# A change to a kernel

A Trainium2 kernel in Tile for eight cores. Each change is traced through the code before it is run; then its result is given, and at the end why.

## The inputs

From the reference program:

~~~python
D_MODEL = 2048
BATCH = 1
SEQ = 256
DEPTH = 1
N_MEM = 256
WIDTH_A = D_MODEL
WIDTH_B = D_MODEL
MIX_WIDTH = WIDTH_A + WIDTH_B
HEAD_DIM = 128
N_HEADS_B = WIDTH_B // HEAD_DIM
CONV_WIDTH_A = 3
CONV_WIDTH_B = 4
LRU_C = 8.0
XATTN_HEADS = 4
XATTN_HEAD_DIM = D_MODEL // XATTN_HEADS
IN_COLS = 4 * WIDTH_A + 2 * WIDTH_B
RMS_EPS = 1e-6
kernel_name = "hymba_shortconv_rglru_memxattn"
_drawn_inputs = setup_float32
def setup_float32(seed: int = 0) -> dict:
    key = jax.random.key(0)
    ks = jax.random.split(key, 24)
    f32 = jnp.float32
    nrm = lambda k, shape, scale: jax.random.normal(k, shape, f32) * scale
    a_base = jax.random.uniform(ks[10], (DEPTH, WIDTH_B), f32, 0.9, 0.999)
    return {
        "x": nrm(ks[0], (BATCH, SEQ, D_MODEL), 1.0),
        "mem": nrm(ks[1], (BATCH, N_MEM, D_MODEL), 1.0),
        "norm_mix_g": 1.0 + nrm(ks[2], (DEPTH, D_MODEL), 0.02),
        "w_in": nrm(ks[3], (DEPTH, D_MODEL, IN_COLS), D_MODEL ** -0.5),
        "conv_a_w": nrm(ks[4], (DEPTH, CONV_WIDTH_A, WIDTH_A), CONV_WIDTH_A ** -0.5),
        "conv_a_b": nrm(ks[5], (DEPTH, WIDTH_A), 0.01),
        "conv_b_w": nrm(ks[6], (DEPTH, CONV_WIDTH_B, WIDTH_B), CONV_WIDTH_B ** -0.5),
        "conv_b_b": nrm(ks[7], (DEPTH, WIDTH_B), 0.01),
        "w_rgate": nrm(ks[8], (DEPTH, N_HEADS_B, HEAD_DIM, HEAD_DIM), HEAD_DIM ** -0.5),
        "b_rgate": nrm(ks[9], (DEPTH, WIDTH_B), 0.01),
        "w_igate": nrm(ks[11], (DEPTH, N_HEADS_B, HEAD_DIM, HEAD_DIM), HEAD_DIM ** -0.5),
        "b_igate": nrm(ks[12], (DEPTH, WIDTH_B), 0.01),
        "lru_lambda": jnp.log(a_base) - jnp.log1p(-a_base),
        "w_out": nrm(ks[13], (DEPTH, MIX_WIDTH, D_MODEL), MIX_WIDTH ** -0.5),
        "norm_x_g": 1.0 + nrm(ks[14], (DEPTH, D_MODEL), 0.02),
        "norm_mem_g": 1.0 + nrm(ks[15], (DEPTH, D_MODEL), 0.02),
        "w_q": nrm(ks[16], (DEPTH, D_MODEL, D_MODEL), D_MODEL ** -0.5),
        "w_kv": nrm(ks[17], (DEPTH, D_MODEL, 2 * D_MODEL), D_MODEL ** -0.5),
        "w_o": nrm(ks[18], (DEPTH, D_MODEL, D_MODEL), D_MODEL ** -0.5),
        "norm_f_g": 1.0 + nrm(ks[19], (D_MODEL,), 0.02),
    }
def setup_float32(seed=0):
    import zlib
    import numpy as np
    out = dict(_drawn_inputs(seed))
    spreads = {}
    factors = {'norm_mix_g': 3.364,
     'conv_a_b': 43.589,
     'conv_b_b': 57.664,
     'b_rgate': 64.0,
     'b_igate': 64.0,
     'norm_x_g': 28.575,
     'norm_mem_g': 27.149,
     'norm_f_g': 8.526}
    for name, (base, spread) in spreads.items():
        noise = np.random.default_rng([zlib.crc32(name.encode()), seed]).standard_normal(out[name].shape)
        drawn = base * np.exp(spread * noise) if base else spread * noise
        out[name] = __import__('jax').numpy.asarray(drawn.astype(out[name].dtype))
    for name, factor in factors.items():
        out[name] = (out[name] * factor).astype(out[name].dtype)
    return out
def setup_inputs():
    return {k: jnp.asarray(v).astype(jnp.bfloat16) for k, v in setup_float32(0).items()}
~~~

## The kernel

This version passes the check below.

~~~python
import concourse.bass as bass
from concourse import mybir
from concourse.replica_groups import get_cc_xor_peer_info
BF = mybir.dt.bfloat16
F16 = mybir.dt.float16
F32 = mybir.dt.float32
ACT = mybir.ActivationFunctionType
ALU = mybir.AluOpType
AX = mybir.AxisListType
ET = mybir.EngineType
ALL = ("core_a", "core_b", "hbm")
RG = [list(range(8))]
YS = 1.0 / 64.0
EPS = 1e-6
def input_shard_spec():
    return {
        "mem": (None, ALL, None),
        "conv_a_w": (None, None, ALL),
        "conv_a_b": (None, ALL),
        "conv_b_w": (None, None, ALL),
        "conv_b_b": (None, ALL),
        "w_rgate": (None, ALL, None, None),
        "b_rgate": (None, ALL),
        "w_igate": (None, ALL, None, None),
        "b_igate": (None, ALL),
        "lru_lambda": (None, ALL),
        "norm_x_g": (None, ALL),
        "w_q": (None, None, ALL),
        "w_o": (None, None, ALL),
        "norm_f_g": (ALL,),
    }
def kernel(tc, ins, outs):
    nc = tc.nc
    out = outs[0]
    V, S, G, T = nc.vector, nc.scalar, nc.gpsimd, nc.tensor
    with tc.sbuf_pool(name="sb", bufs=1) as sb, tc.sbuf_pool(name="wp", bufs=7) as wp, tc.tile_pool(
        name="ps", bufs=8, space=bass.MemoryType.PSUM
    ) as pp:
        def st(shape, dt, name):
            return sb.tile(shape, dt, name=name)
        def bank(shape, dt, name):
            return pp.tile(shape, dt, name=name, tag="bank")
        xt = sb.tile([128, 2, 2048], BF, name="xt", tag="x8")
        xT = sb.tile([128, 16, 256], F16, name="xT", tag="xT")
        xo = st([128, 2, 256], BF, "xo")
        memr = st([32, 2048], BF, "memr")
        mnr = st([32, 2048], F16, "mnr")
        mTs = st([128, 16, 32], F16, "mTs")
        mT = st([128, 8, 16, 32], F16, "mT")
        mc = st([128, 16, 8, 32], F16, "mc")
        wi = [wp.tile([128, 16, 256], BF, name="wi%d" % g, tag="w8") for g in range(6)]
        wo4 = st([128, 4, 2048], BF, "wout")
        wk = wp.tile([128, 16, 256], BF, name="wk", tag="w8")
        wq = wp.tile([128, 16, 256], BF, name="wq", tag="w8")
        wv = wp.tile([128, 16, 256], BF, name="wv", tag="w8")
        wo = wp.tile([128, 16, 256], BF, name="wo", tag="w8")
        rg = st([128, 2, 128], BF, "rgw")
        ig = st([128, 2, 128], BF, "igw")
        grow = st([16, 128], BF, "grow")
        mgrow = st([16, 128], BF, "mgrow")
        prow = st([48, 128], BF, "prow")
        gpr = st([128, 16], F32, "gpr")
        prm = st([128, 48], F32, "prm")
        gfb = st([128, 256], BF, "gfb")
        idb = st([128, 128], BF, "idb")
        idbs = st([128, 128], BF, "idbs")
        idh = st([128, 128], F16, "idh")
        idf = st([128, 128], F32, "idf")
        onf = st([128, 128], F32, "onf")
        one = st([128, 1], F32, "one")
        eps1 = st([128, 1], F32, "eps1")
        eps2 = st([128, 1], F32, "eps2")
        warm = st([128, 512], BF, "warm")
        ra = [st([128, 8, 256], F16, "ra%d" % t) for t in range(2)]
        rh = [st([128, 8, 2, 128], F16, "rh%d" % t) for t in range(2)]
        rs = [st([128, 8, 1], F32, "rs%d" % t) for t in range(2)]
        rp = [st([128, 2, 128], F16, "rp%d" % t) for t in range(2)]
        rk = st([128, 2, 256], F16, "rk")
        ro0 = [st([128, 8, 128], F16, "ro0%d" % j) for j in range(2)]
        ro1 = st([128, 8, 2, 128], F16, "ro1")
        rf = [st([128, 8, 130], F32, "rf%d" % t) for t in range(2)]
        shared = [mT[:]] + [b[:] for b in ra + rh + rs + rp + ro0 + rf + [rk, ro1]]
        cc_cm = tc.collective(replica_groups=RG, shared_outs=shared, sems=15)
        cc = cc_cm.__enter__()
        ms_cm = tc.manual_schedule(engines={ET.PE, ET.Activation, ET.DVE, ET.Pool, ET.SP})
        ms_cm.__enter__()
        G.memset(warm[:], 0.0)
        V.memset(onf[:], 1.0)
        G.affine_select(out=idf[:], in_=onf[:], compare_op=ALU.is_equal, fill=0.0, base=0,
                        pattern=[[-1, 128]], channel_multiplier=1)
        V.memset(one[:], 1.0)
        oneb = st([128, 1], BF, "oneb")
        V.memset(oneb[:], 1.0)
        V.memset(eps1[:], EPS)
        tiny = st([128, 1], F32, "tiny")
        V.memset(tiny[:], 1e-30)
        V.memset(eps2[:], EPS * YS * YS)
        V.tensor_copy(idb[:], idf[:])
        V.tensor_copy(idh[:], idf[:])
        V.tensor_scalar(idbs[:], idf[:], YS, None, ALU.mult)
        xbp = st([128, 2, 260], F32, "xbp")
        V.memset(xbp[:, :, 0:4], 0.0)
        cvp = st([128, 2, 260], F32, "cvp")
        V.memset(cvp[:, :, 0:4], 0.0)
        x0 = ins["x"][0].rearrange("(t p) d -> p t d", p=128)
        def xload(eng, c):
            eng.dma_start(out=xt[:, :, c * 512 : c * 512 + 512], in_=x0[:, :, c * 512 : c * 512 + 512])
        xload(nc.sync, 0)
        nc.sync.dma_start(out=grow[:], in_=ins["norm_mix_g"].rearrange("a (j p) -> (a j) p", p=128))
        xload(nc.sync, 1)
        xload(nc.sync, 2)
        S.preload_act_table_set("natural_log_exp_and_others")
        pida = S.partition_id()
        for c in range(0, 12, 4):
            if c == 8:
                xload(S, 3)
            S.dma_start(
                out=wi[0][:, c : c + 4, :],
                in_=ins["w_in"][0, c * 128 : c * 128 + 512, bass.ds(pida * 256 + 2048 * 4, 256)].rearrange(
                    "(k p) c -> p k c", p=128))
        PR = {}
        row = 0
        for name, n in (
            ("lru_lambda", 2), ("conv_b_w", 8), ("conv_b_b", 2), ("b_rgate", 2), ("b_igate", 2),
            ("conv_a_w", 6), ("conv_a_b", 2), ("norm_x_g", 2),
        ):
            PR[name] = row
            G.dma_start(
                out=prow[row : row + n, :],
                in_=ins[name].rearrange("a k (j p) -> (a k j) p", p=128)
                if len(ins[name].shape) == 3
                else ins[name].rearrange("a (j p) -> (a j) p", p=128),
            )
            row += n
        NP = row
        pid = nc.sync.partition_id()
        GO = [4, 5, 3, 2, 0, 1]
        chain = []
        def thr(ins_, depth=3):
            if len(chain) >= depth:
                tc.add_manual_dep(ins_.ins, chain[-depth].ins.name,
                                  mybir.DependencyInfo(mybir.DependencyClass.Sync, mybir.DependencyReason.DATA),
                                  reason="load window")
            chain.append(ins_)
            return ins_
        def after(ins_, trig):
            tc.add_manual_dep(ins_.ins, trig.ins.name,
                              mybir.DependencyInfo(mybir.DependencyClass.Sync, mybir.DependencyReason.DATA),
                              reason="send first")
        def wload(dst, src, c, step):
            return thr(nc.sync.dma_start(
                out=dst[:, c : c + step, :],
                in_=src[c * 128 : (c + step) * 128, :].rearrange("(k p) c -> p k c", p=128),
            ))
        def win(g):
            return ins["w_in"][0, :, bass.ds(pid * 256 + 2048 * g, 256)]
        wload(wi[0], win(GO[0]), 12, 4)
        for c in range(0, 16, 4):
            wload(wi[1], win(GO[1]), c, 4)
            if c == 4:
                nc.sync.dma_start(out=memr[:], in_=ins["mem"][0])
        nc.sync.dma_start(out=mgrow[:], in_=ins["norm_mem_g"].rearrange("a (j p) -> (a j) p", p=128))
        nc.sync.dma_start(out=rg[:], in_=ins["w_rgate"][0].rearrange("h i j -> i h j"))
        nc.sync.dma_start(out=ig[:], in_=ins["w_igate"][0].rearrange("h i j -> i h j"))
        for i in range(2, 6):
            for c in range(0, 16, 8):
                wload(wi[i], win(GO[i]), c, 8)
        xr = ins["x"][0, :, bass.ds(pid * 256, 256)]
        nc.sync.dma_start(out=xo[:], in_=xr.rearrange("(t p) d -> p t d", p=128))
        for h in (1, 0):
            for k in range(2):
                thr(nc.sync.dma_start(
                    out=wo4[:, 2 * h + k, :],
                    in_=ins["w_out"][0, bass.ds(pid * 256 + 2048 * h + 128 * k, 128), :],
                ))
        for c in (0, 8):
            wload(wk, ins["w_kv"][0, :, bass.ds(pid * 256, 256)], c, 8)
        nc.sync.dma_start(out=gfb[:], in_=ins["norm_f_g"].rearrange("(o d) -> o d", o=1).to_broadcast([128, 256]))
        def col(name, k=0, j=0, n=1):
            r = PR[name] + 2 * k + j
            return prm[:, r : r + n]
        wb = bank([128, 512], F32, "warmb")
        for i in range(3):
            T.matmul(wb[:], warm[:, 0:128], warm[:], start=i == 0, stop=i == 2)
        b0 = bank([128, 256], F32, "pj0a")
        b1 = bank([128, 256], F32, "pj0b")
        sq8 = st([128, 2, 4], F32, "sq8")
        junk = st([128, 512], BF, "junk")
        def proj0(c):
            for k in range(4 * c, 4 * c + 4):
                T.matmul(b0[:], wi[0][:, k, 0:128], xT[:, k, :], start=k == 0, stop=k == 15)
                T.matmul(b1[:], wi[0][:, k, 128:256], xT[:, k, :], start=k == 0, stop=k == 15)
        pps = bank([128, 48], BF, "pps")
        ssq = st([128, 2], F32, "ssq")
        lam = prm[:, PR["lru_lambda"] : PR["lru_lambda"] + 2]
        sp = st([128, 8], F32, "sp")
        for c in range(4):
            tps = {}
            for k in range(4 * c, 4 * c + 4):
                tps[k] = bank([128, 256], BF, "tp")
                for t in range(2):
                    T.transpose(tps[k][:, t * 128 : t * 128 + 128], xt[:, t, k * 128 : k * 128 + 128], idb[:])
            if c == 0:
                gps = bank([128, 16], BF, "gps")
                T.transpose(gps[:], grow[:], idb[:16, :16])
                V.tensor_copy(gpr[:], gps[:])
            for t in range(2):
                S.activation(junk[:], xt[:, t, c * 512 : c * 512 + 512], ACT.Square, accum_out=sq8[:, t, c : c + 1])
            for k in range(4 * c, 4 * c + 4):
                V.tensor_scalar(xT[:, k, :], tps[k][:], gpr[:, k : k + 1], None, ALU.mult)
            if c:
                proj0(c - 1)
        V.tensor_reduce(ssq[:], sq8[:], AX.X, ALU.add)
        def rsqrt(dst, src, eps, n):
            tmp = st([n, dst.shape[1]], F32, "rt%d" % nc.next_id())
            S.activation(tmp[:], src, ACT.Ln, scale=1.0 / 2048.0, bias=eps[:n, :])
            S.activation(dst, tmp[:], ACT.Exp, scale=-0.5)
        rx = st([128, 2], F32, "rx")
        rsqrt(rx[:], ssq[:], eps1, 128)
        msq = st([32, 4], F32, "msq")
        for c in range(4):
            S.activation(junk[:32, :], memr[:, c * 512 : c * 512 + 512], ACT.Square, accum_out=msq[:, c : c + 1])
        proj0(3)
        rbp = bank([128, 256], F32, "rbp")
        dgs = []
        for t in range(2):
            dg = st([128, 128], F32, "dg%d" % t)
            V.tensor_scalar(dg[:], idf[:], rx[:, t : t + 1], None, ALU.mult)
            dgs.append(dg)
        def pmm(b, i, j, ks):
            for k in ks:
                T.matmul(b, wi[i][:, k, j * 128 : j * 128 + 128], xT[:, k, :], start=k == 0, stop=k == 15)
        for t in range(2):
            T.matmul(rbp[:, t * 128 : t * 128 + 128], onf[:], dgs[t][:], start=True, stop=True)
        T.transpose(pps[:, :NP], prow[:NP, :], idb[:NP, :NP])
        g0 = bank([128, 256], F32, "pj1a")
        g1 = bank([128, 256], F32, "pj1b")
        for c in range(0, 16, 4):
            pmm(g0[:], 1, 0, range(c, c + 4))
            pmm(g1[:], 1, 1, range(c, c + 4))
        rb = st([128, 1, 256], F32, "rb")
        V.tensor_copy(rb[:, 0, :], rbp[:])
        V.tensor_copy(prm[:, :NP], pps[:, :NP])
        rbB = rb[:].to_broadcast([128, 2, 256])
        V.tensor_tensor(xbp[:, 0, 4:260], b0[:], rb[:, 0, :], ALU.mult)
        V.tensor_tensor(xbp[:, 1, 4:260], b1[:], rb[:, 0, :], ALU.mult)
        def proj(i):
            b = bank([128, 2, 256], F32, "pj%d" % i)
            for j in range(2):
                pmm(b[:, j, :], i, j, range(16))
            return b
        def gather(dst, src, sem, pat):
            inc = cc.remote_dma_broadcast_einops(dst, src, remote_sem=cc.sems[sem], repeat=pat)
            trig = cc.last_trigger
            cc.wait_inc(cc.sems[sem], inc, acquire=[dst])
            return trig
        xc = st([128, 2, 256], F32, "xc")
        xch = st([128, 2, 256], F16, "xch")
        for j in range(2):
            S.activation(xc[:, j, :], xbp[:, j, 1:257], ACT.Identity, scale=col("conv_b_w", 0, j), bias=col("conv_b_b", 0, j))
        mss = st([32, 1], F32, "mss")
        V.tensor_reduce(mss[:], msq[:], AX.X, ALU.add)
        V.tensor_scalar(sp[:, 0:2], lam, -1.0, None, ALU.mult)
        V.tensor_tensor(sp[:, 2:4], sp[:, 0:2], lam, ALU.min)
        S.activation(sp[:, 4:6], sp[:, 2:4], ACT.Exp)
        S.activation(sp[:, 6:8], sp[:, 4:6], ACT.Ln, bias=one[:])
        mrs = st([32, 1], F32, "mrs")
        rsqrt(mrs[:], mss[:], eps1, 32)
        S.preload_act_table_set("exp_and_others")
        for k in range(1, 4):
            for j in range(2):
                V.scalar_tensor_tensor(xc[:, j, :], xbp[:, j, 1 + k : 257 + k], col("conv_b_w", k, j), xc[:, j, :], ALU.mult, ALU.add)
        for j in range(2):
            S.copy(xch[:, j, :], xc[:, j, :])
        gbn = st([128, 2, 256], F32, "gbn")
        V.tensor_tensor(gbn[:, 0, :], g0[:], rb[:, 0, :], ALU.mult)
        V.tensor_tensor(gbn[:, 1, :], g1[:], rb[:, 0, :], ALU.mult)
        V.tensor_scalar(sp[:, 0:2], sp[:, 0:2], 0.0, None, ALU.max)
        kc = st([128, 4], F32, "kc")
        spv = st([128, 2], F32, "spv")
        V.tensor_tensor(spv[:], sp[:, 0:2], sp[:, 6:8], ALU.add)
        V.tensor_scalar(kc[:, 0:2], spv[:], -4.0, None, ALU.mult)
        V.tensor_scalar(kc[:, 2:4], spv[:], 2.0, None, ALU.mult)
        hb = st([128, 4], F32, "hb")
        V.tensor_scalar(hb[:], col("b_rgate", 0, 0, 4), 0.5, None, ALU.mult)
        V.tensor_scalar(mnr[:], memr[:], mrs[:], None, ALU.mult)
        tr = st([128, 2, 256], F32, "tr")
        ti = st([128, 2, 256], F32, "ti")
        gp0 = bank([128, 256], F32, "pj2a")
        gp1 = bank([128, 256], F32, "pj2b")
        pmm(gp0[:], 2, 0, range(16))
        for w, o, hbc in ((rg, tr, 0), (ig, ti, 2)):
            gpb = bank([128, 2, 256], F32, "gate%d" % hbc)
            for j in range(2):
                T.matmul(gpb[:, j, :], w[:, j, :], xch[:, j, :], start=True, stop=True)
            for j in range(2):
                S.activation(o[:, j, :], gpb[:, j, :], ACT.Tanh, scale=0.5, bias=hb[:, hbc + j : hbc + j + 1])
        pmm(gp1[:], 2, 1, range(16))
        av = st([128, 2, 256], F32, "av")
        th = st([128, 2, 256], F32, "th")
        for j in range(2):
            S.activation(th[:, j, :], tr[:, j, :], ACT.Tanh, scale=kc[:, 2 + j : 3 + j], bias=kc[:, 2 + j : 3 + j])
        for j in range(2):
            S.activation(av[:, j, :], tr[:, j, :], ACT.Exp, scale=kc[:, j : j + 1], bias=kc[:, j : j + 1])
        tgb = st([128, 2, 256], F32, "tgb")
        S.activation(tgb[:], gbn[:], ACT.Tanh, scale=0.5)
        u = ti
        V.scalar_tensor_tensor(u[:], ti[:], 1.0, xc[:], ALU.add, ALU.mult)
        sg = tgb
        V.scalar_tensor_tensor(sg[:], tgb[:], 1.0, gbn[:], ALU.add, ALU.mult)
        rb2 = st([128, 1, 256], F32, "rb2")
        V.tensor_tensor(rb2[:], rb[:], rb[:], ALU.mult)
        rb2B = rb2[:].to_broadcast([128, 2, 256])
        gn = st([128, 2, 256], F32, "gn")
        V.tensor_tensor(gn[:, 0, :], gp0[:], rb[:, 0, :], ALU.mult)
        V.tensor_tensor(gn[:, 1, :], gp1[:], rb[:, 0, :], ALU.mult)
        tg = st([128, 2, 256], F32, "tg")
        S.activation(tg[:], gn[:], ACT.Tanh, scale=0.5)
        S.preload_act_table_set("natural_log_exp_and_others")
        S.activation(th[:], th[:], ACT.Ln, bias=tiny[:])
        S.activation(th[:], th[:], ACT.Exp, scale=0.5)
        V.scalar_tensor_tensor(gn[:], tg[:], 1.0, gn[:], ALU.add, ALU.mult)
        V.tensor_tensor(gn[:], gn[:], rbB, ALU.mult)
        cp = proj(3)
        mtp = bank([128, 16, 32], F16, "mtp")
        for k in range(16):
            T.transpose(mtp[:, k, :], mnr[:, k * 128 : k * 128 + 128], idh[:32, :32])
        gmp = bank([128, 16], BF, "gmp")
        T.transpose(gmp[:], mgrow[:], idb[:16, :16])
        gmr = st([128, 16], F32, "gmr")
        V.tensor_copy(gmr[:], gmp[:])
        gm = gmr[:].unsqueeze(2).to_broadcast([128, 16, 32])
        cs = st([128, 2, 256], F32, "cs")
        V.tensor_tensor(cs[:], cp[:], rb2B, ALU.mult)
        V.tensor_tensor(mTs[:], mtp[:], gm, ALU.mult)
        gather(mT[:], mTs[:], 0, "R p k i -> S p R k i")
        V.scalar_tensor_tensor(th[:], av[:], 1.0, th[:], ALU.add, ALU.mult)
        V.tensor_tensor(u[:, :, 1:256], u[:, :, 1:256], th[:, :, 1:256], ALU.mult)
        hh = tr
        for j in range(2):
            V.tensor_tensor_scan(hh[:, j, :], av[:, j, :], u[:, j, :], 0.0, ALU.mult, ALU.add)
        yb = st([128, 2, 256], F16, "yb")
        V.scalar_tensor_tensor(yb[:], hh[:], YS * 0.25, sg[:], ALU.mult, ALU.mult)
        vp = proj(4)
        V.tensor_tensor(cvp[:, :, 4:260], vp[:], cs[:], ALU.mult)
        bp = proj(5)
        ca = st([128, 2, 256], F32, "ca")
        for j in range(2):
            V.tensor_scalar(ca[:, j, :], cvp[:, j, 2:258], col("conv_a_w", 0, j), col("conv_a_b", 0, j), ALU.mult, ALU.add)
        for k in range(1, 3):
            for j in range(2):
                V.scalar_tensor_tensor(ca[:, j, :], cvp[:, j, 2 + k : 258 + k], col("conv_a_w", k, j), ca[:, j, :], ALU.mult, ALU.add)
        V.scalar_tensor_tensor(ca[:], ca[:], YS * 0.5, gn[:], ALU.mult, ALU.mult)
        ya = st([128, 2, 256], F16, "ya")
        for t in range(2):
            ts = slice(t * 128, t * 128 + 128)
            V.tensor_tensor(ya[:, :, ts], bp[:, :, ts], ca[:, :, ts], ALU.mult)
        mf = mc[:].rearrange("p k r i -> p k (r i)")
        pht = sb.tile([128, 2, 8, 256], F16, name="pht", tag="xT")
        def wout(t):
            ts = slice(t * 128, t * 128 + 128)
            cols = ((0, 512), (512, 1024), (1024, 1536), (1536, 1792), (1792, 2048))
            bs = [bank([128, b - a], F32, "wb%d_%d" % (t, n)) for n, (a, b) in enumerate(cols)]
            yk = ((yb, 0, 2), (yb, 1, 3), (ya, 0, 0), (ya, 1, 1))
            def mm(n, i):
                y, j, kk = yk[i]
                T.matmul(bs[n][:], y[:, j, ts], wo4[:, kk, cols[n][0] : cols[n][1]], start=i == 0, stop=i == 3)
            if t == 0:
                for i in range(2):
                    for n in range(5):
                        mm(n, i)
            pf = pht[:, t].rearrange("p a b -> p (a b)")
            for n in range(5):
                for i in range(2 if t == 0 else 0, 4):
                    mm(n, i)
                o = pf[:, cols[n][0] : cols[n][1]]
                ev = V.tensor_copy(o, bs[n][:]) if n in (1, 3) else S.copy(o, bs[n][:])
            inc = cc.remote_dma_broadcast_einops(
                ra[t][:], pht[:, t], remote_sem=cc.sems[1 + t], rearrange="R p S f -> S p R f")
            cc.wait_inc(cc.sems[1 + t], inc, acquire=[ra[t][:]])
            return ev
        hg = [st([128, 2, 128], F16, "hg%d" % t) for t in range(2)]
        hs = [st([128, 2, 128], F16, "hs%d" % t) for t in range(2)]
        hq = [st([128, 2, 128], BF, "hq%d" % t) for t in range(2)]
        ssl = [st([128, 1], F32, "ssl%d" % t) for t in range(2)]
        def hsum(t):
            bs = [bank([128, 128], F32, "hb%d_%d" % (t, dt)) for dt in range(2)]
            for dt in range(2):
                ds = slice(dt * 128, dt * 128 + 128)
                T.matmul(bs[dt][:], xo[:, t, ds], idbs[:], start=True, stop=False)
                for r in range(8):
                    T.matmul(bs[dt][:], ra[t][:, r, ds], idh[:], start=False, stop=r == 7)
                ev = V.tensor_scalar(hg[t][:, dt, :], bs[dt][:], col("norm_x_g", 0, dt), None, ALU.mult)
            gather(rh[t][:], hg[t][:], 3 + t, "R p k i -> S p R k i")
            for dt in range(2):
                S.activation(hq[t][:, dt, :], bs[dt][:], ACT.Square)
                S.copy(hs[t][:, dt, :], bs[dt][:])
            return ev
        def hss(t):
            sp_ = bank([128, 1], F32, "ss%d" % t)
            for dt in range(2):
                T.matmul(sp_[:], hq[t][:, dt, :], oneb[:], start=dt == 0, stop=dt == 1)
            V.tensor_copy(ssl[t][:], sp_[:])
            gather(rs[t][:], ssl[t][:], 5 + t, "R p i -> S p R i")
        K16 = st([128, 2, 256], F16, "K16")
        V16 = st([128, 2, 256], F16, "V16")
        def kproj(j):
            b = bank([128, 256], F32, "kp%d" % j)
            for k in range(16):
                T.matmul(b[:], wk[:, k, j * 128 : j * 128 + 128], mT[:, :, k, :], start=k == 0, stop=k == 15)
            S.copy(K16[:, j, :], b[:])
        vb = {}
        def vproj(m, ks=range(16)):
            if ks[0] == 0:
                vb[m] = bank([128, 256], F32, "vp%d" % m)
            for k in ks:
                T.matmul(vb[m][:], mf[:, k, m * 128 : m * 128 + 128], wv[:, k, :], start=k == 0, stop=k == 15)
            if ks[-1] == 15:
                S.copy(V16[:, m, :], vb[m][:])
        def vproj1(j):
            b = bank([128, 128], F32, "vq%d" % j)
            js = slice(j * 128, j * 128 + 128)
            for k in range(16):
                T.matmul(b[:], mf[:, k, 128:256], wv[:, k, js], start=k == 0, stop=k == 15)
            S.copy(V16[:, 1, js], b[:])
        q16 = [st([128, 2, 128], F16, "q%d" % t) for t in range(2)]
        sc = [st([128, 1], F32, "sc%d" % t) for t in range(2)]
        def qproj(t, j):
            b = bank([128, 128], F32, "qb%d%d" % (t, j))
            for k in range(16):
                T.matmul(b[:], wq[:, k, j * 128 : j * 128 + 128], rh[t][:, k // 2, k % 2, :], start=k == 0, stop=k == 15)
            return V.tensor_copy(q16[t][:, j, :], b[:])
        def to_peer(dst, src, sem):
            for arm in tc.SwitchCoreId([ET.Pool], n=128):
                peer = get_cc_xor_peer_info(arm.logical, 1)
                cc.remote_dma(dst, src, remote_sem=cc.sems[sem], pid=peer.peer_pid,
                              routing_id=peer.peer_routing_id, dma_engine_mask=peer.peer_dma_mask)
            cc.wait_inc(cc.sems[sem], 16, acquire=[dst])
        sbk = {}
        def score_own(t):
            s = sbk[t] = bank([128, 256], F32, "sb%d" % t)
            for j in range(2):
                T.matmul(s[:], q16[t][:, j, :], K16[:, j, :], start=j == 0, stop=False)
        def score_peer(t):
            s = sbk[t]
            for j in range(2):
                T.matmul(s[:], rp[t][:, j, :], rk[:, j, :], start=False, stop=j == 1)
        def scale(t):
            ss = st([128, 1], F32, "sst%d" % t)
            V.tensor_reduce(ss[:], rs[t][:].rearrange("p r o -> p (r o)"), AX.X, ALU.add)
            rsqrt(sc[t][:], ss[:], eps2, 128)
            V.tensor_scalar(sc[t][:], sc[t][:], 512 ** -0.5, None, ALU.mult)
        o16 = [st([128, 2, 128], F16, "o%d" % t) for t in range(2)]
        p16 = [st([128, 256], F16, "p16_%d" % t) for t in range(2)]
        sm = [st([128, 1], F32, "sm%d" % t) for t in range(2)]
        dr = [st([128, 128], F16, "dr%d" % t) for t in range(2)]
        def soft(t):
            mx = st([128, 1], F32, "mx%d" % t)
            V.reduce_max(mx[:], sbk[t][:], AX.X)
            nb = st([128, 1], F32, "nb%d" % t)
            V.scalar_tensor_tensor(nb[:], mx[:], -1.0, sc[t][:], ALU.mult, ALU.mult)
            S.activation(p16[t][:], sbk[t][:], ACT.Exp, scale=sc[t][:], bias=nb[:], accum_out=sm[t][:])
            V.reciprocal(sm[t][:], sm[t][:])
            V.tensor_scalar(dr[t][:], idh[:], sm[t][:], None, ALU.mult)
        pTs = [st([128, 2, 128], F16, "pTs%d" % t) for t in range(2)]
        def pt_(t):
            for m in range(2):
                b = bank([128, 128], F32, "pT%d%d" % (t, m))
                T.matmul(b[:], p16[t][:, m * 128 : m * 128 + 128], dr[t][:], start=True, stop=True)
                if m:
                    S.copy(pTs[t][:, m, :], b[:])
                else:
                    V.tensor_copy(pTs[t][:, m, :], b[:])
        def pv(t, j):
            ob = bank([128, 128], F32, "ob%d%d" % (t, j))
            for m in range(2):
                T.matmul(ob[:], V16[:, m, j * 128 : j * 128 + 128], pTs[t][:, m, :], start=m == 0, stop=m == 1)
            if j:
                S.activation(o16[t][:, j, :], ob[:], ACT.Copy, scale=YS)
            else:
                V.tensor_scalar(o16[t][:, j, :], ob[:], YS, None, ALU.mult)
            if t == 0:
                gather(ro0[j][:], o16[t][:, j, :], (9, 14)[j], "R p i -> S p R i")
            elif j:
                gather(ro1[:], o16[t][:], 10, "R p k i -> S p R k i")
        ots = sb.tile([128, 2, 8, 256], BF, name="ots", tag="x8")
        def oproj(t):
            bs = [bank([128, 128], F32, "of%d_%d" % (t, dt)) for dt in range(2)]
            for dt in range(2):
                T.matmul(bs[dt][:], hs[t][:, dt, :], idh[:], start=True, stop=False)
            if t == 0:
                wm = bank([128, 512], F32, "warm2")
                for i in range(4):
                    T.matmul(wm[:], warm[:, 0:128], warm[:], start=i == 0, stop=i == 3)
            if t == 0:
                for k in range(8):
                    for dt in range(2):
                        T.matmul(bs[dt][:], ro0[0][:, k, :], wo[:, 2 * k, dt * 128 : dt * 128 + 128], start=False, stop=False)
            for dt in range(2):
                ds = slice(dt * 128, dt * 128 + 128)
                if t == 0:
                    for k in range(8):
                        T.matmul(bs[dt][:], ro0[1][:, k, :], wo[:, 2 * k + 1, ds], start=False, stop=k == 7)
                else:
                    for k in range(16):
                        T.matmul(bs[dt][:], ro1[:, k // 2, k % 2, :], wo[:, k, ds], start=False, stop=k == 15)
                fj = st([128, 128], BF, "fj%d%d" % (t, dt))
                V.tensor_tensor(rf[t][:, 0, 2 + 64 * dt : 66 + 64 * dt].bitcast(F16), bs[dt][:], gfb[:, ds], ALU.mult)
                S.activation(fj[:], bs[dt][:], ACT.Square, accum_out=rf[t][:, 0, dt : dt + 1])
            n = sum(bin(get_cc_xor_peer_info(0, r).peer_dma_mask).count("1") for r in range(1, 8))
            for arm in tc.SwitchCoreId([ET.Pool], n=128):
                r = arm.logical % 8
                if r == 0:
                    cc.wait_inc(cc.sems[11 + t], n, acquire=[rf[t][:, 1:8, :]])
                else:
                    peer = get_cc_xor_peer_info(arm.logical, r)
                    cc.remote_dma(rf[t][:, r, :], rf[t][:, 0, :], remote_sem=cc.sems[11 + t], pid=peer.peer_pid,
                                  routing_id=peer.peer_routing_id, dma_engine_mask=peer.peer_dma_mask)
        def final(t):
            tot = st([128, 1], F32, "tot%d" % t)
            V.tensor_reduce(tot[:], rf[t][:, :, 0:2], AX.XY, ALU.add)
            rr = st([128, 1], F32, "rr%d" % t)
            rsqrt(rr[:], tot[:], eps2, 128)
            for a in (0, 4):
                V.tensor_scalar(ots[:, t, a : a + 3, :], rf[t][:, a : a + 3, 2:130].bitcast(F16), rr[:], None, ALU.mult)
                S.activation(ots[:, t, a + 3 : a + 4, :], rf[t][:, a + 3 : a + 4, 2:130].bitcast(F16), ACT.Copy, scale=rr[:])
                nc.sync.dma_start(
                    out=out[0, t * 128 : t * 128 + 128, a * 256 : a * 256 + 1024],
                    in_=ots[:, t, a : a + 4].rearrange("p r f -> p (r f)"))
        for c in (0,):
            wload(wq, ins["w_q"][0], c, 8)
        e_r0 = wout(0)
        after(wload(wq, ins["w_q"][0], 8, 8), e_r0)
        for k in range(0, 16, 4):
            V.tensor_copy(mc[:, k : k + 4, :, :], mT[:, :, k : k + 4, :].rearrange("p r k i -> p k r i"))
        wout(1)
        wvs = ins["w_kv"][0, :, bass.ds(pid * 256 + 2048, 256)]
        e_h0 = hsum(0)
        for t in range(2):
            V.memset(rf[t][:], 0.0)
        after(wload(wv, wvs, 0, 8), e_h0)
        kproj(0)
        e_h1 = hsum(1)
        after(wload(wv, wvs, 8, 8), e_h1)
        hss(0)
        kproj(1)
        to_peer(rk[:], K16[:], 13)
        hss(1)
        qproj(0, 0)
        e_q0 = qproj(0, 1)
        to_peer(rp[0][:], q16[0][:], 7)
        after(wload(wo, ins["w_o"][0], 0, 4), e_q0)
        scale(0)
        qproj(1, 0)
        e_q1 = qproj(1, 1)
        to_peer(rp[1][:], q16[1][:], 8)
        for c in range(4, 16, 4):
            after(wload(wo, ins["w_o"][0], c, 4), e_q1)
        scale(1)
        score_own(0)
        vproj(0, range(8))
        score_peer(0)
        soft(0)
        vproj(0, range(8, 16))
        score_own(1)
        score_peer(1)
        soft(1)
        vproj1(0)
        pt_(0)
        vproj1(1)
        pt_(1)
        pv(0, 0)
        pv(0, 1)
        pv(1, 0)
        pv(1, 1)
        oproj(0)
        oproj(1)
        final(0)
        final(1)
        ms_cm.__exit__(None, None, None)
        cc_cm.__exit__(None, None, None)
~~~

## The check

Each version is built for the chip and then run in the instruction-level simulator with its race detector on. The run must end, and the outputs must be finite and agree with the reference within bounds. A version can fail by a data race, a semaphore race, a deadlock, NaN or inf, wrong values, a read of memory that it has not written, or a refusal by the build. The simulator fills memory that was never written with NaN and refuses most reads of bytes that still belong to an earlier tile. Tile gives a tile its slot at its first write; tiles of one tag take their slots in the order in which the code first writes them, while other ready work may be reordered; a deadlock over slots is found when the kernel is built.

## Change 1, to the kernel above

~~~diff
--- before.py
+++ after.py
@@ -73,13 +73,13 @@
         warm = st([128, 512], BF, "warm")
         ra = [st([128, 8, 256], F16, "ra%d" % t) for t in range(2)]
         rh = [st([128, 8, 2, 128], F16, "rh%d" % t) for t in range(2)]
-        rs = [st([128, 8, 1], F32, "rs%d" % t) for t in range(2)]
+        rs = st([128, 8, 2], F32, "rs")
         rp = [st([128, 2, 128], F16, "rp%d" % t) for t in range(2)]
         rk = st([128, 2, 256], F16, "rk")
         ro0 = [st([128, 8, 128], F16, "ro0%d" % j) for j in range(2)]
-        ro1 = st([128, 8, 2, 128], F16, "ro1")
+        ro1 = [st([128, 8, 128], F16, "ro1%d" % j) for j in range(2)]
         rf = [st([128, 8, 130], F32, "rf%d" % t) for t in range(2)]
-        shared = [mT[:]] + [b[:] for b in ra + rh + rs + rp + ro0 + rf + [rk, ro1]]
+        shared = [mT[:]] + [b[:] for b in ra + rh + rp + ro0 + ro1 + rf + [rk, rs]]
         cc_cm = tc.collective(replica_groups=RG, shared_outs=shared, sems=15)
         cc = cc_cm.__enter__()
         ms_cm = tc.manual_schedule(engines={ET.PE, ET.Activation, ET.DVE, ET.Pool, ET.SP})
@@ -132,6 +132,8 @@
                 else ins[name].rearrange("a (j p) -> (a j) p", p=128),
             )
             row += n
+        for t in range(2):
+            G.memset(rf[t][:], 0.0)
         NP = row
         pid = nc.sync.partition_id()
         GO = [4, 5, 3, 2, 0, 1]
@@ -218,26 +220,29 @@
         rx = st([128, 2], F32, "rx")
         rsqrt(rx[:], ssq[:], eps1, 128)
         msq = st([32, 4], F32, "msq")
-        for c in range(4):
-            S.activation(junk[:32, :], memr[:, c * 512 : c * 512 + 512], ACT.Square, accum_out=msq[:, c : c + 1])
+        def memsq(cs):
+            for c in cs:
+                S.activation(junk[:32, :], memr[:, c * 512 : c * 512 + 512], ACT.Square, accum_out=msq[:, c : c + 1])
+        memsq((0, 1))
         proj0(3)
+        def pmm(b, i, j, ks):
+            for k in ks:
+                T.matmul(b, wi[i][:, k, j * 128 : j * 128 + 128], xT[:, k, :], start=k == 0, stop=k == 15)
+        g0 = bank([128, 256], F32, "pj1a")
+        g1 = bank([128, 256], F32, "pj1b")
         rbp = bank([128, 256], F32, "rbp")
         dgs = []
         for t in range(2):
             dg = st([128, 128], F32, "dg%d" % t)
             V.tensor_scalar(dg[:], idf[:], rx[:, t : t + 1], None, ALU.mult)
             dgs.append(dg)
-        def pmm(b, i, j, ks):
-            for k in ks:
-                T.matmul(b, wi[i][:, k, j * 128 : j * 128 + 128], xT[:, k, :], start=k == 0, stop=k == 15)
-        for t in range(2):
-            T.matmul(rbp[:, t * 128 : t * 128 + 128], onf[:], dgs[t][:], start=True, stop=True)
-        T.transpose(pps[:, :NP], prow[:NP, :], idb[:NP, :NP])
-        g0 = bank([128, 256], F32, "pj1a")
-        g1 = bank([128, 256], F32, "pj1b")
         for c in range(0, 16, 4):
             pmm(g0[:], 1, 0, range(c, c + 4))
             pmm(g1[:], 1, 1, range(c, c + 4))
+            if c == 0:
+                for t in range(2):
+                    T.matmul(rbp[:, t * 128 : t * 128 + 128], onf[:], dgs[t][:], start=True, stop=True)
+                T.transpose(pps[:, :NP], prow[:NP, :], idb[:NP, :NP])
         rb = st([128, 1, 256], F32, "rb")
         V.tensor_copy(rb[:, 0, :], rbp[:])
         V.tensor_copy(prm[:, :NP], pps[:, :NP])
@@ -258,14 +263,10 @@
         xch = st([128, 2, 256], F16, "xch")
         for j in range(2):
             S.activation(xc[:, j, :], xbp[:, j, 1:257], ACT.Identity, scale=col("conv_b_w", 0, j), bias=col("conv_b_b", 0, j))
-        mss = st([32, 1], F32, "mss")
-        V.tensor_reduce(mss[:], msq[:], AX.X, ALU.add)
         V.tensor_scalar(sp[:, 0:2], lam, -1.0, None, ALU.mult)
         V.tensor_tensor(sp[:, 2:4], sp[:, 0:2], lam, ALU.min)
         S.activation(sp[:, 4:6], sp[:, 2:4], ACT.Exp)
         S.activation(sp[:, 6:8], sp[:, 4:6], ACT.Ln, bias=one[:])
-        mrs = st([32, 1], F32, "mrs")
-        rsqrt(mrs[:], mss[:], eps1, 32)
         S.preload_act_table_set("exp_and_others")
         for k in range(1, 4):
             for j in range(2):
@@ -283,7 +284,6 @@
         V.tensor_scalar(kc[:, 2:4], spv[:], 2.0, None, ALU.mult)
         hb = st([128, 4], F32, "hb")
         V.tensor_scalar(hb[:], col("b_rgate", 0, 0, 4), 0.5, None, ALU.mult)
-        V.tensor_scalar(mnr[:], memr[:], mrs[:], None, ALU.mult)
         tr = st([128, 2, 256], F32, "tr")
         ti = st([128, 2, 256], F32, "ti")
         gp0 = bank([128, 256], F32, "pj2a")
@@ -304,6 +304,8 @@
             S.activation(av[:, j, :], tr[:, j, :], ACT.Exp, scale=kc[:, j : j + 1], bias=kc[:, j : j + 1])
         tgb = st([128, 2, 256], F32, "tgb")
         S.activation(tgb[:], gbn[:], ACT.Tanh, scale=0.5)
+        memsq((2, 3))
+        mss = st([32, 1], F32, "mss")
         u = ti
         V.scalar_tensor_tensor(u[:], ti[:], 1.0, xc[:], ALU.add, ALU.mult)
         sg = tgb
@@ -312,6 +314,7 @@
         V.tensor_tensor(rb2[:], rb[:], rb[:], ALU.mult)
         rb2B = rb2[:].to_broadcast([128, 2, 256])
         gn = st([128, 2, 256], F32, "gn")
+        V.tensor_reduce(mss[:], msq[:], AX.X, ALU.add)
         V.tensor_tensor(gn[:, 0, :], gp0[:], rb[:, 0, :], ALU.mult)
         V.tensor_tensor(gn[:, 1, :], gp1[:], rb[:, 0, :], ALU.mult)
         tg = st([128, 2, 256], F32, "tg")
@@ -319,9 +322,22 @@
         S.preload_act_table_set("natural_log_exp_and_others")
         S.activation(th[:], th[:], ACT.Ln, bias=tiny[:])
         S.activation(th[:], th[:], ACT.Exp, scale=0.5)
+        mrs = st([32, 1], F32, "mrs")
+        rsqrt(mrs[:], mss[:], eps1, 32)
         V.scalar_tensor_tensor(gn[:], tg[:], 1.0, gn[:], ALU.add, ALU.mult)
         V.tensor_tensor(gn[:], gn[:], rbB, ALU.mult)
         cp = proj(3)
+        cs = st([128, 2, 256], F32, "cs")
+        V.tensor_tensor(cs[:], cp[:], rb2B, ALU.mult)
+        V.tensor_scalar(mnr[:], memr[:], mrs[:], None, ALU.mult)
+        V.scalar_tensor_tensor(th[:], av[:], 1.0, th[:], ALU.add, ALU.mult)
+        V.tensor_tensor(u[:, :, 1:256], u[:, :, 1:256], th[:, :, 1:256], ALU.mult)
+        hh = tr
+        for j in range(2):
+            V.tensor_tensor_scan(hh[:, j, :], av[:, j, :], u[:, j, :], 0.0, ALU.mult, ALU.add)
+        yb = st([128, 2, 256], F16, "yb")
+        V.scalar_tensor_tensor(yb[:], hh[:], YS * 0.25, sg[:], ALU.mult, ALU.mult)
+        vp = proj(4)
         mtp = bank([128, 16, 32], F16, "mtp")
         for k in range(16):
             T.transpose(mtp[:, k, :], mnr[:, k * 128 : k * 128 + 128], idh[:32, :32])
@@ -330,18 +346,8 @@
         gmr = st([128, 16], F32, "gmr")
         V.tensor_copy(gmr[:], gmp[:])
         gm = gmr[:].unsqueeze(2).to_broadcast([128, 16, 32])
-        cs = st([128, 2, 256], F32, "cs")
-        V.tensor_tensor(cs[:], cp[:], rb2B, ALU.mult)
         V.tensor_tensor(mTs[:], mtp[:], gm, ALU.mult)
         gather(mT[:], mTs[:], 0, "R p k i -> S p R k i")
-        V.scalar_tensor_tensor(th[:], av[:], 1.0, th[:], ALU.add, ALU.mult)
-        V.tensor_tensor(u[:, :, 1:256], u[:, :, 1:256], th[:, :, 1:256], ALU.mult)
-        hh = tr
-        for j in range(2):
-            V.tensor_tensor_scan(hh[:, j, :], av[:, j, :], u[:, j, :], 0.0, ALU.mult, ALU.add)
-        yb = st([128, 2, 256], F16, "yb")
-        V.scalar_tensor_tensor(yb[:], hh[:], YS * 0.25, sg[:], ALU.mult, ALU.mult)
-        vp = proj(4)
         V.tensor_tensor(cvp[:, :, 4:260], vp[:], cs[:], ALU.mult)
         bp = proj(5)
         ca = st([128, 2, 256], F32, "ca")
@@ -380,28 +386,33 @@
             cc.wait_inc(cc.sems[1 + t], inc, acquire=[ra[t][:]])
             return ev
         hg = [st([128, 2, 128], F16, "hg%d" % t) for t in range(2)]
+        ra2 = [st([128, 2, 4, 128], F16, "ra2%d" % t) for t in range(2)]
         hs = [st([128, 2, 128], F16, "hs%d" % t) for t in range(2)]
         hq = [st([128, 2, 128], BF, "hq%d" % t) for t in range(2)]
-        ssl = [st([128, 1], F32, "ssl%d" % t) for t in range(2)]
+        ssl = st([128, 2], F32, "ssl")
         def hsum(t):
             bs = [bank([128, 128], F32, "hb%d_%d" % (t, dt)) for dt in range(2)]
             for dt in range(2):
                 ds = slice(dt * 128, dt * 128 + 128)
+                V.tensor_tensor(ra2[t][:, dt], ra[t][:, 0:4, ds], ra[t][:, 4:8, ds], ALU.add)
+            for dt in range(2):
+                ds = slice(dt * 128, dt * 128 + 128)
                 T.matmul(bs[dt][:], xo[:, t, ds], idbs[:], start=True, stop=False)
-                for r in range(8):
-                    T.matmul(bs[dt][:], ra[t][:, r, ds], idh[:], start=False, stop=r == 7)
+                for r in range(4):
+                    T.matmul(bs[dt][:], ra2[t][:, dt, r, :], idh[:], start=False, stop=r == 3)
                 ev = V.tensor_scalar(hg[t][:, dt, :], bs[dt][:], col("norm_x_g", 0, dt), None, ALU.mult)
             gather(rh[t][:], hg[t][:], 3 + t, "R p k i -> S p R k i")
             for dt in range(2):
                 S.activation(hq[t][:, dt, :], bs[dt][:], ACT.Square)
                 S.copy(hs[t][:, dt, :], bs[dt][:])
             return ev
-        def hss(t):
-            sp_ = bank([128, 1], F32, "ss%d" % t)
-            for dt in range(2):
-                T.matmul(sp_[:], hq[t][:, dt, :], oneb[:], start=dt == 0, stop=dt == 1)
-            V.tensor_copy(ssl[t][:], sp_[:])
-            gather(rs[t][:], ssl[t][:], 5 + t, "R p i -> S p R i")
+        def hss():
+            for t in range(2):
+                sp_ = bank([128, 1], F32, "ss%d" % t)
+                for dt in range(2):
+                    T.matmul(sp_[:], hq[t][:, dt, :], oneb[:], start=dt == 0, stop=dt == 1)
+                V.tensor_copy(ssl[:, t : t + 1], sp_[:])
+            gather(rs[:], ssl[:], 5, "R p i -> S p R i")
         K16 = st([128, 2, 256], F16, "K16")
         V16 = st([128, 2, 256], F16, "V16")
         def kproj(j):
@@ -417,12 +428,15 @@
                 T.matmul(vb[m][:], mf[:, k, m * 128 : m * 128 + 128], wv[:, k, :], start=k == 0, stop=k == 15)
             if ks[-1] == 15:
                 S.copy(V16[:, m, :], vb[m][:])
-        def vproj1(j):
-            b = bank([128, 128], F32, "vq%d" % j)
+        def vproj1(j, ks=range(16)):
+            if ks[0] == 0:
+                vb[2 + j] = bank([128, 128], F32, "vq%d" % j)
+            b = vb[2 + j]
             js = slice(j * 128, j * 128 + 128)
-            for k in range(16):
+            for k in ks:
                 T.matmul(b[:], mf[:, k, 128:256], wv[:, k, js], start=k == 0, stop=k == 15)
-            S.copy(V16[:, 1, js], b[:])
+            if ks[-1] == 15:
+                S.copy(V16[:, 1, js], b[:])
         q16 = [st([128, 2, 128], F16, "q%d" % t) for t in range(2)]
         sc = [st([128, 1], F32, "sc%d" % t) for t in range(2)]
         def qproj(t, j):
@@ -447,7 +461,7 @@
                 T.matmul(s[:], rp[t][:, j, :], rk[:, j, :], start=False, stop=j == 1)
         def scale(t):
             ss = st([128, 1], F32, "sst%d" % t)
-            V.tensor_reduce(ss[:], rs[t][:].rearrange("p r o -> p (r o)"), AX.X, ALU.add)
+            V.tensor_reduce(ss[:], rs[:, :, t : t + 1].rearrange("p r o -> p (r o)"), AX.X, ALU.add)
             rsqrt(sc[t][:], ss[:], eps2, 128)
             V.tensor_scalar(sc[t][:], sc[t][:], 512 ** -0.5, None, ALU.mult)
         o16 = [st([128, 2, 128], F16, "o%d" % t) for t in range(2)]
@@ -460,6 +474,7 @@
             nb = st([128, 1], F32, "nb%d" % t)
             V.scalar_tensor_tensor(nb[:], mx[:], -1.0, sc[t][:], ALU.mult, ALU.mult)
             S.activation(p16[t][:], sbk[t][:], ACT.Exp, scale=sc[t][:], bias=nb[:], accum_out=sm[t][:])
+        def soft2(t):
             V.reciprocal(sm[t][:], sm[t][:])
             V.tensor_scalar(dr[t][:], idh[:], sm[t][:], None, ALU.mult)
         pTs = [st([128, 2, 128], F16, "pTs%d" % t) for t in range(2)]
@@ -479,10 +494,7 @@
                 S.activation(o16[t][:, j, :], ob[:], ACT.Copy, scale=YS)
             else:
                 V.tensor_scalar(o16[t][:, j, :], ob[:], YS, None, ALU.mult)
-            if t == 0:
-                gather(ro0[j][:], o16[t][:, j, :], (9, 14)[j], "R p i -> S p R i")
-            elif j:
-                gather(ro1[:], o16[t][:], 10, "R p k i -> S p R k i")
+            gather((ro0, ro1)[t][j][:], o16[t][:, j, :], (9, 14, 10, 6)[2 * t + j], "R p i -> S p R i")
         ots = sb.tile([128, 2, 8, 256], BF, name="ots", tag="x8")
         def oproj(t):
             bs = [bank([128, 128], F32, "of%d_%d" % (t, dt)) for dt in range(2)]
@@ -490,20 +502,16 @@
                 T.matmul(bs[dt][:], hs[t][:, dt, :], idh[:], start=True, stop=False)
             if t == 0:
                 wm = bank([128, 512], F32, "warm2")
-                for i in range(4):
-                    T.matmul(wm[:], warm[:, 0:128], warm[:], start=i == 0, stop=i == 3)
-            if t == 0:
-                for k in range(8):
-                    for dt in range(2):
-                        T.matmul(bs[dt][:], ro0[0][:, k, :], wo[:, 2 * k, dt * 128 : dt * 128 + 128], start=False, stop=False)
+                for i in range(2):
+                    T.matmul(wm[:], warm[:, 0:128], warm[:], start=i == 0, stop=i == 1)
+            ro = (ro0, ro1)[t]
+            for k in range(8):
+                for dt in range(2):
+                    T.matmul(bs[dt][:], ro[0][:, k, :], wo[:, 2 * k, dt * 128 : dt * 128 + 128], start=False, stop=False)
             for dt in range(2):
                 ds = slice(dt * 128, dt * 128 + 128)
-                if t == 0:
-                    for k in range(8):
-                        T.matmul(bs[dt][:], ro0[1][:, k, :], wo[:, 2 * k + 1, ds], start=False, stop=k == 7)
-                else:
-                    for k in range(16):
-                        T.matmul(bs[dt][:], ro1[:, k // 2, k % 2, :], wo[:, k, ds], start=False, stop=k == 15)
+                for k in range(8):
+                    T.matmul(bs[dt][:], ro[1][:, k, :], wo[:, 2 * k + 1, ds], start=False, stop=k == 7)
                 fj = st([128, 128], BF, "fj%d%d" % (t, dt))
                 V.tensor_tensor(rf[t][:, 0, 2 + 64 * dt : 66 + 64 * dt].bitcast(F16), bs[dt][:], gfb[:, ds], ALU.mult)
                 S.activation(fj[:], bs[dt][:], ACT.Square, accum_out=rf[t][:, 0, dt : dt + 1])
@@ -522,7 +530,8 @@
             rr = st([128, 1], F32, "rr%d" % t)
             rsqrt(rr[:], tot[:], eps2, 128)
             for a in (0, 4):
-                V.tensor_scalar(ots[:, t, a : a + 3, :], rf[t][:, a : a + 3, 2:130].bitcast(F16), rr[:], None, ALU.mult)
+                V.tensor_scalar(ots[:, t, a : a + 2, :], rf[t][:, a : a + 2, 2:130].bitcast(F16), rr[:], None, ALU.mult)
+                V.tensor_scalar(ots[:, t, a + 2 : a + 3, :], rf[t][:, a + 2 : a + 3, 2:130].bitcast(F16), rr[:], None, ALU.mult)
                 S.activation(ots[:, t, a + 3 : a + 4, :], rf[t][:, a + 3 : a + 4, 2:130].bitcast(F16), ACT.Copy, scale=rr[:])
                 nc.sync.dma_start(
                     out=out[0, t * 128 : t * 128 + 128, a * 256 : a * 256 + 1024],
@@ -535,41 +544,41 @@
             V.tensor_copy(mc[:, k : k + 4, :, :], mT[:, :, k : k + 4, :].rearrange("p r k i -> p k r i"))
         wout(1)
         wvs = ins["w_kv"][0, :, bass.ds(pid * 256 + 2048, 256)]
+        kproj(0)
         e_h0 = hsum(0)
-        for t in range(2):
-            V.memset(rf[t][:], 0.0)
         after(wload(wv, wvs, 0, 8), e_h0)
-        kproj(0)
+        kproj(1)
         e_h1 = hsum(1)
         after(wload(wv, wvs, 8, 8), e_h1)
-        hss(0)
-        kproj(1)
         to_peer(rk[:], K16[:], 13)
-        hss(1)
         qproj(0, 0)
         e_q0 = qproj(0, 1)
+        hss()
         to_peer(rp[0][:], q16[0][:], 7)
         after(wload(wo, ins["w_o"][0], 0, 4), e_q0)
         scale(0)
+        scale(1)
+        vproj(0, range(8))
         qproj(1, 0)
         e_q1 = qproj(1, 1)
         to_peer(rp[1][:], q16[1][:], 8)
         for c in range(4, 16, 4):
             after(wload(wo, ins["w_o"][0], c, 4), e_q1)
-        scale(1)
         score_own(0)
-        vproj(0, range(8))
         score_peer(0)
         soft(0)
+        soft2(0)
         vproj(0, range(8, 16))
         score_own(1)
         score_peer(1)
         soft(1)
         vproj1(0)
         pt_(0)
-        vproj1(1)
+        soft2(1)
+        vproj1(1, range(12))
+        pv(0, 0)
+        vproj1(1, range(12, 16))
         pt_(1)
-        pv(0, 0)
         pv(0, 1)
         pv(1, 0)
         pv(1, 1)
~~~

### Trace

1. Hunks in order.
- `rs` becomes one [128,8,2] F32 tile; `ro1` becomes two [128,8,128] F16 tiles; `shared` is rewritten.
- `rf` memsets move from V late to G, after the `prow` loads.
- `memsq` splits the four Squares; `g0`, `g1` are first written before `rbp`, `pps`.
- The `mss`, `mrs`, `mnr` work moves later; `cs`, the scan chain, `yb` and `vp` now precede `mtp`.
- `hsum` gains `ra2` (F16, two tiles) and four matmuls instead of eight; `ssl` is [128,2]; `hss()` sends once on semaphore 5.
- `vproj1` takes `ks`; `scale` reads a slice of `rs`; `soft2` is split off.
- `pv` gathers every half on (9,14,10,6); `oproj` uses `ro[0]`, `ro[1]`; `final` splits one tensor_scalar.
- The main sequence is reordered.

2. Semaphores, `sems=15`. Users: mT 0; ra 1, 2; rh 3, 4; rs 5; rp 7, 8; ro0 9, 14; ro1 10, 6; rf 11, 12; rk 13. Could 6 still serve `rs`? `gather(rs[:], ssl[:], 5, ...)` is now the only rs send, so 6 is free. `(9, 14, 10, 6)[2 * t + j]` gives 9, 14, 10, 6 for the four calls. All fifteen have one use each, and each wait takes the `inc` of its own send. No increments mix.

3. Gather shapes. "R p i -> S p R i" with `ssl` [128,2] gives S=128-row destination with R=8, i=2, matching `rs`. For `ro1[j]`, source [128,128] gives [128,8,128]. In `scale`, `rs[:, :, t : t + 1].rearrange("p r o -> p (r o)")` merges r (step 2, count 8) with o (step 1, count 1). A merge that compares steps without regard to the unit count would refuse it; as an access pattern it is a plain step of 2 elements, legal for V. The printed lines do not show the merge rule. A small build risk remains.

4. `rf` zeros on Pool. Who else writes? V and S write row 0 in `oproj`, peers write rows 1..7. Can a peer write before this core's memset is done? A peer's `rf` send follows its matmuls over `ro0`, hence this core's `ro0` gather, which follows V and PE work over `mT`. That work waits for the receipt of `mT`. If that receipt is taken on Pool, as `SwitchCoreId([ET.Pool])` around the `rf` `wait_inc` suggests, it comes after the memset, and the Trainium skill states that the GpSimd queue is strict FIFO. It also warns that consecutive Pool instructions are no barrier between Q7 cores; but a completion of a later Pool instruction across all cores comes after each core's share of the memset, if the receipt is such an instruction. Row 0 is a tracked local overlap, so V waits for the memset. The placement is also after the collective is entered, and many exchanges precede the first `rf` send. `rf` is in SBUF, which Pool may write. No race is found.

5. First section, PSUM. Live banks at `proj0(3)`: b0, b1. Then `pmm(g0)`, `pmm(g1)` take two freed tp banks, `rbp` and `pps` two more: six. `gp0` and `gate0` make eight; `gate2` needs one of b0, b1, rbp, pps freed. V frees those with `rb`, `prm` and the two `xbp` products, none of which depends on the gate. At c==0 PE stops for `dgs`: V makes them from `rx`, S makes `rx` before `memsq((0, 1))`. No wait points back at PE's g0, g1. The two g groups are in separate banks, so the start of one cannot clear the other's bits. This closes.

6. `mss` chain. S: `memsq((2, 3))` after the `tgb` Tanh. V: `sg`, `rb2`, then `tensor_reduce(mss, msq)` after all four columns of `msq`, then `gn`. S: `tg` waits for `gn`, then Ln, Exp of `th`, then `rsqrt(mrs)`. V: `gn` stt needs `tg`; `cs` needs PE's `cp`; `mnr` needs `mrs`. Each wait points backwards. `junk` is touched by S alone at this stage. Square under `exp_and_others`: the Trainium skill says that the back end normally puts a load before an activation that needs one, so a missing entry costs time only.

7. `mtp` after `vp`. PE: cp, vp, sixteen transposes of `mnr`, gmp, then bp. V: `mnr`, th, u, scans, `yb`, `gmr`, `mTs`, then `cvp` from `vp`. PE's transposes need `mnr`, early on V; V's `mTs` needs mtp; V's `cvp` needs `vp`, already issued. Banks cp, vp, mtp, gmp, bp fit. `tr` as `hh` is overwritten after S's reads, a tracked dependency. No cycle.

8. `hsum`. `ra2[t][:, dt]` is [128,4,128]; inputs `ra[t][:, 0:4, ds]` and `[4:8]` are F16, both start at partition 0, so the two-quadrant warning does not apply. For r=0..3 the pairs are (0,4), (1,5), (2,6), (3,7): all eight ranks once. stop at r==3. VectorE computes in fp32 and rounds once to F16, about 2^-11 relative, small against F16 operands already there. Both `dt` slices are written before the matmuls. Closed.

9. Does the F16 `ra2` growth overflow? It adds 4096 bytes per partition. Sum: weights 57344 + 16384; xt, xT, mT, mc 32768; ra, rh, ro, rf 32896; xo, memr, mnr, mTs 10240; the 2048-byte float tiles (xc, gbn, tr, ti, av, th, tgb, gn, tg, cs, ca) 22528; xbp, cvp 4160; the remaining tiles about 30.6 KB. About 207000 in all, against about 212,800 usable: some 6000 bytes left. It fits unless the collective takes much itself, which is not printed.

10. New main order on PE: kproj(0), hsum(0), kproj(1), hsum(1), qproj(0), hss, vproj(0, 0..7), qproj(1), scores. kproj needs `wk`, loaded early, and `mT`. vproj(0) needs wv rows 0..7, loaded after `e_h0`, and `mc`. SP order wq, wv 0 (e_h0), wv 8 (e_h1), wo 0 (e_q0), the rest (e_q1): each trigger precedes its first PE consumer. Pool order: rh0, rh1, rk, rs, rp0, rp1; rs needs `ssl`, made after `q16[0]`, which needs only rh0. All cores run one order, so no send waits for a later receipt.

11. `vproj1(1, range(12))` opens `vb[3]` with start at k=0; `pv(0,0)` writes another bank; `range(12, 16)` has ks[0]=12, reuses `vb[3]`, stops at 15 and copies. `pv(0,0)` reads V16 columns 0..127, written by vproj(0)'s second half and `vproj1(0)`. `pv(0,1)` follows the copy of columns 128..255. `dr[1]` from `soft2(1)` precedes `pt_(1)`; `dr[0]` precedes `pt_(0)`. Live banks stay under eight.

12. `oproj`. For t=1, `ro1[0][:, k]` meets wo row block 2k and `ro1[1][:, k]` meets 2k+1, the former `k // 2, k % 2` pairing. The of banks open with `hs` start=True and close at k==7. The `final` split covers a, a+1, then a+2, with S at a+3: all four ranks.

13. Weighing: no certain fault was met. The riskiest new access is the early Pool memset of `rf`, closed by the receipts and exchanges that follow it before any peer's `rf` send. Residual doubts are the unit-dim merge in `scale` and the roughly 6000 bytes of room. The forecast is a pass.

Verdict before the run: it passes the check (chance of passing: 81 in 100).

### Result

The version failed with a data race.

~~~text
concourse.bass_interp.WorkerRaceCondition: Worker process crashed during simulation: 1 (exit code 1)
Worker 1 raised bass_rust.RaceCondition: Multi-core race on rf0_151: prior op issued by core 0, current op issued by core 2 (detected on core 0)
WRITE(rf0_151) without proper synchronization with prior op WRITE(rf0_151) which is core 0 Pool instruction #16, but this WRITE is only synchronized with core 0 Pool instructions through #7.
Prior Instruction I-194 :  PL Memset wait:S[DMAHOSTGEN0_88]>=16 out=[dt.float32@rf0_151_set:[[1040, 128], [1, 1040]]] mode=Const constant=0  update:S[Pool_88]++1 layer=timed_kernel
Current Instruction I-1481 :  PL RemoteDMAHostgenTriggerAnt wait:S[monotonic_255]>=R[Pool_monotonic_255_cnt] out=[dt.float32@rf0_151_set+260:[[1040, 128], [1, 130]]] in=[dt.float32@rf0_151_set:[[1040, 128], [1, 130]]] local_sem_update=SyncUpdate(sync_type='semaphore', id=138, ant_name='DMAHOSTGEN2_88', update_mode='sem-add-imm', update_value=16, update_reg=None) dma_engine_masks=[65535] alu_ops=[0] n_srcs=[1] n_dsts=[1] dst_core_ids=[4] dst_routing_ids=[0] dst_write_sems=[112] dst_write_sem_names=['collective_11_88'] src_core_ids=[256] src_read_sems=[256] src_read_sem_names=['']  layer=timed_k [cut]
Prior Instruction Traceback:
File "kernel.py", line 136, in kernel
G.memset(rf[t][:], 0.0)
Current Instruction Traceback:
File "kernel.py", line 585, in kernel
oproj(0)
File "kernel.py", line 525, in oproj
cc.remote_dma(rf[t][:, r, :], rf[t][:, 0, :], remote_sem=cc.sems[11 + t], pid=peer.peer_pid,
~~~

## Trying a fix

Core 2's rf[0] send in `oproj(0)` writes core 0's row 1, at byte offset 260. It is ordered behind core 0's Pool instructions through #7 only; the clear `G.memset(rf[t][:], 0.0)` is #16. Step 4 closed this with a receipt on Pool, but `cc.wait_inc` executes nothing there by default. Core 0's earlier sends are issued by Pool, yet wait for their sources, written by V or S, and issue order does not prove #16 complete. The old V clear came before the V copies that those sends waited for. A repair must put the clear's completion behind a peer's rf send. Changing the engine to V in the same early place covers both `rf` tiles through `mTs` and `o16[0][:, 0, :]`. No other shared buffer is cleared on Pool.

~~~diff
--- before.py
+++ after.py
@@ -134,5 +134,5 @@
             row += n
         for t in range(2):
-            G.memset(rf[t][:], 0.0)
+            V.memset(rf[t][:], 0.0)
         NP = row
         pid = nc.sync.partition_id()
~~~

V clears both tiles before it makes `mTs` and `o16[0]`. A peer cannot finish `oproj(0)` without core 0's ro0[0] half, whose send waits for a later V instruction, so both clears are ordered. The printed wait on DMAHOSTGEN0_88 may now hold V early; likely it comes from entering the collective and needs nothing later from V. Space and semaphore counts stay unchanged. A hidden value fault or another late race is the smaller remaining risk. Chance of passing: 88 in 100.

The patched version passed the check.

The pass confirms that V's clear cures the race; it was not run on a chip. The origin of the wait on DMAHOSTGEN0_88 was only guessed: the lines that make it are not printed. "row 1, at byte offset 260" is false: 260 = 2 × 130 elements, row 2. "the clear's completion behind a peer's rf send" is reversed. "The old V clear" preceded `hg[1]` and `o16`, but not the sources of the `mT`, `ra` and `rh[0]` sends.

## Why change 1 failed

The rule, from the message: a remote write must be ordered after the earlier write's completion. Through the exchanges, a peer's push is ordered only after what this core's sends, on which that push depends, were themselves ordered after. In the passing kernel `V.memset(rf[t][:], 0.0)` stood before later V writes such as `o16`, and V's order carried it to the peers.

On a chip the memset would be over long before the push, and only the checker objects.

The trace in hindsight. Step 4 looked at the right pair and closed it wrongly. It rested on "If that receipt is taken on Pool, as `SwitchCoreId([ET.Pool])` around the `rf` `wait_inc` suggests". The printed `cc.wait_inc(cc.sems[sem], inc, acquire=[dst])` names `mT` as the buffer, not `rf`, and `mT` is read by V and PE, so nothing on Pool is held.

The step also cited the skill's warning that consecutive Pool instructions are no barrier, then set it aside with a conditional. Following who waits for the memset would have shown the gap: the next local touch of `rf` is in `oproj`, past the last send that core 2 needs.

Step 2 is loose too: semaphores 7, 8 and 13 wait for 16, and 11 and 12 for `n`, not for a returned `inc`. Step 3 reads S as the 128 rows; `p` is that axis, and S is no axis of the [128,8,2] tile `rs`. Step 13 inherits the fault of step 4. The unit-dim merge and the space doubt did not materialise: the patched version was built and passed.

To carry over. When the initial write of a buffer that peers push into is added or moved, find a wait that covers its completion and comes no later than a send the peer's push depends on. Queue position before the triggers, or a `wait_inc` naming another buffer, gives no such order.
